# A change to a kernel

A Trainium2 kernel in raw Bass for eight cores. Each change is traced through the code before it is run; then its result is given, and at the end why.

## The inputs

From the reference program:

~~~python
D_MODEL = 1024
BATCH = 4
SEQ = 4096
DEPTH = 1
N_META = 16
D_MIX = D_MODEL
D_CONV = D_MIX // 2
D_SSM = D_MIX - D_CONV
CONV_WIDTH = 31
SSM_GROUP = 16
N_SSM_GROUPS = D_SSM // SSM_GROUP
SSM_STATE = 64
N_DIR = 2
D_FF = 4 * D_MODEL
D_IN_PROJ = 2 * D_CONV + D_SSM
DT_MIN = 1e-3
DT_MAX = 1e-1
NORM_EPS = 1e-5
def setup_inputs(seed: int = 0) -> dict:
    key = jax.random.key(seed)
    ks = jax.random.split(key, 24)
    f32 = jnp.float32
    def nrm(k, shape, scale):
        return jax.random.normal(k, shape, f32) * scale
    ssm_shape = (DEPTH, N_DIR, N_SSM_GROUPS, SSM_STATE)
    n_idx = jnp.arange(SSM_STATE, dtype=f32)
    return {
        'x': nrm(ks[0], (BATCH, SEQ, D_MODEL), 1.0),
        'meta_tokens': nrm(ks[1], (N_META, D_MODEL), 1.0),
        'norm_mix_g': 1.0 + nrm(ks[2], (DEPTH, D_MODEL), 0.01),
        'w_in': nrm(ks[3], (DEPTH, D_MODEL, D_IN_PROJ), D_MODEL ** -0.5),
        'conv_w': nrm(ks[4], (DEPTH, CONV_WIDTH, D_CONV), CONV_WIDTH ** -0.5),
        'conv_b': nrm(ks[5], (DEPTH, D_CONV), 0.01),
        'conv_ln_g': 1.0 + nrm(ks[6], (DEPTH, D_CONV), 0.01),
        'conv_ln_b': nrm(ks[7], (DEPTH, D_CONV), 0.01),
        'ssm_lam_re': -0.5 + nrm(ks[8], ssm_shape, 0.01),
        'ssm_lam_im': math.pi * n_idx + nrm(ks[9], ssm_shape, 0.01),
        'ssm_log_dt': jax.random.uniform(ks[10], (DEPTH, N_DIR, N_SSM_GROUPS), f32,
                                         math.log(DT_MIN), math.log(DT_MAX)),
        'ssm_b_re': nrm(ks[11], (DEPTH, N_DIR, N_SSM_GROUPS, SSM_STATE, SSM_GROUP), (2 * SSM_GROUP) ** -0.5),
        'ssm_b_im': nrm(ks[12], (DEPTH, N_DIR, N_SSM_GROUPS, SSM_STATE, SSM_GROUP), (2 * SSM_GROUP) ** -0.5),
        'ssm_c_re': nrm(ks[13], (DEPTH, N_DIR, N_SSM_GROUPS, SSM_GROUP, SSM_STATE), SSM_STATE ** -0.5),
        'ssm_c_im': nrm(ks[14], (DEPTH, N_DIR, N_SSM_GROUPS, SSM_GROUP, SSM_STATE), SSM_STATE ** -0.5),
        'ssm_d': nrm(ks[15], (DEPTH, D_SSM), 1.0),
        'ssm_glu_w': nrm(ks[16], (DEPTH, D_SSM, D_SSM), D_SSM ** -0.5),
        'ssm_glu_b': nrm(ks[17], (DEPTH, D_SSM), 0.01),
        'w_out': nrm(ks[18], (DEPTH, D_MIX, D_MODEL), D_MIX ** -0.5),
        'norm_ffn_g': 1.0 + nrm(ks[19], (DEPTH, D_MODEL), 0.01),
        'w_ff1': nrm(ks[20], (DEPTH, D_MODEL, D_FF), D_MODEL ** -0.5),
        'w_ff2': nrm(ks[21], (DEPTH, D_FF, D_MODEL), D_FF ** -0.5),
        'norm_final_g': 1.0 + nrm(ks[22], (D_MODEL,), 0.01),
    }
~~~

## The kernel

This version passes the check below. Parts that the changes do not touch are left out, as marked.

~~~python
import numpy as np
from contextlib import ExitStack
import concourse.bass as bass
import concourse.mybir as mybir
from concourse.bass_utils import run_bass_kernel_spmd
F32 = mybir.dt.float32
BF16 = mybir.dt.bfloat16
AF = mybir.ActivationFunctionType
ALU = mybir.AluOpType
class _Op:
    __slots__ = ("eng", "seq", "sigval", "dma", "sem", "target")
class Prog:
# ... lines 13 to 15 left out
        self.eng = {"pe": nc.tensor, "act": nc.scalar, "dve": nc.vector, "pool": nc.gpsimd, "sp": nc.sync}
# ... lines 17 to 103 left out
    def op(self, eng, fn, r=(), w=(), sig=True):
        deps = self._deps(r, w)
        o = _Op()
        o.eng = eng
        o.dma = False
        o.sem = None
        o.target = None
        for d in deps:
            self._wait_op(eng, d)
        ins = fn(self.eng[eng])
        self.eseq[eng] += 1
        o.seq = self.eseq[eng]
        if sig:
            self.ecnt[eng] += 1
            o.sigval = self.ecnt[eng]
            ins.then_inc(self.esem[eng], 1)
            self.esigs[eng].append((o.seq, o.sigval))
            if len(self.esigs[eng]) > 4096:
                del self.esigs[eng][:2048]
        else:
            o.sigval = None
        self._record(o, r, w)
        return o
    def dma(self, eng, out, in_, r=(), w=(), final=False):
        deps = self._deps(r, w)
        pool_ = self.dpool[eng]
        i = pool_[self.dnext[eng] % len(pool_)]
        self.dnext[eng] += 1
        if self.dlast[i] is not None:
            deps.append(self.dlast[i])
        for d in deps:
            self._wait_op(eng, d)
        o = _Op()
        o.eng = eng
        o.dma = True
        o.sem = self.dsems[i]
        self.dcum[i] += 16
        o.target = self.dcum[i]
        o.seq = None
        o.sigval = None
        self.eng[eng].dma_start(out=out, in_=in_).then_inc(o.sem, 16)
        self.dlast[i] = o
        self._record(o, r, w)
        if final:
            self.finals.append(o)
        return o
    def emit(self):
        for o in self.finals:
            self._wait_op("sp", o)
        self.root.close()
D = 1024
NOWN = 2048
LT = 4128
NU = 32
def _rows(dram, k0, s):
    return bass.AP(dram.tensor, (8 * k0 + s) * D, [[8 * D, 128], [1, D]])
def _build():
    nc = bass.Bass("TRN2", target_bir_lowering=False, dynamic_dma_scratch_size=4096)
    def din(name, shape):
        return nc.dram_tensor(name, list(shape), F32, kind="ExternalInput").ap()
# ... lines 164 to 180 left out
    out_d = nc.dram_tensor("out", [NOWN, D], F32, kind="ExternalOutput").ap()
# ... lines 182 to 184 left out
    P = Prog(nc)
    rec = [None]
    def op(eng, fn, r=(), w=(), sig=True):
        if rec[0] is None:
            P.op(eng, fn, r, w, sig)
        else:
            rec[0].append((eng, fn, r, w, sig))
# ... lines 192 to 196 left out
    pb = [P.ps("pb%d" % i, [128, 512], F32) for i in range(8)]
    pbk = ["pb%d" % i for i in range(8)]
    UF = 4224
    UO = UF + 16640
# ... lines 201 to 205 left out
    ZS = VV2 + 16384
    WIN = ZS + 33280
# ... lines 208 to 222 left out
    def sb(name, shape, dt, off):
        t = at(name, shape, dt, off)
        P.place(name, name, off, size(shape, dt))
        return t
    ident = sm("ident", [128, 128], BF16)
    pv = sm("pv", [128, 20], F32)
    lnv = sm("lnv", [128, 3, 32], F32)
    blk = sm("blk", [128, 128], F32)
    maskf = sm("maskf", [128, 16], F32)
    dcol = sm("dcol", [128, 8], F32)
    dmsk = sm("dmsk", [128, 8, 16], F32)
    epst = sm("epst", [128, 1], F32)
# ... lines 235 to 237 left out
    ss = [sm("ss%d" % i, [128, 4], F32) for i in range(4)]
# ... lines 239 to 241 left out
    pwre = sm("pwre", [128, 17, NU], F32)
    pwim = sm("pwim", [128, 17, NU], F32)
    pxre = sm("pxre", [128, 9, NU], F32)
    pximx = sm("pximx", [128, 9, NU, 2], F32)
    BBO = smp[0]
    bbar = sm("bbar", [128, NU, 2, 16], F32)
    bbf = sm("bbf", [128, NU * 32 + 16], BF16)
    CMO = smp[0]
# ... lines 250 to 261 left out
    winv = at("winv", [128, 8, 1024], BF16, WIN + 8192)
# ... lines 263 to 270 left out
    tiles = [("sp", 0, 0)] + [("far", b, q) for b in range(4) for q in range(4)] + \
# ... lines 272 to 293 left out
    def norm_sq(n):
        nr, xt, xk, z, zk, s4, sk = norm_bufs(n)
        op("act", lambda e: e.activation(z[:nr, :], xt[:nr, :], AF.Square, scale=1.0 / 32.0, accum_out=s4[:nr, 0:1]), r=[xk], w=[zk, sk])
    def norm_pow(n):
        nr, xt, xk, z, zk, s4, sk = norm_bufs(n)
        op("pool", lambda e: e.tensor_scalar(s4[:nr, 2:3], s4[:nr, 0:1], 1e-5, None, op0=ALU.add), r=[sk], w=[sk])
        op("pool", lambda e: e.tensor_tensor(s4[:nr, 1:2], s4[:nr, 2:3], mhalf[:nr, 0:1], op=ALU.pow), r=[sk, "mhalf"], w=[sk])
    def norm_z(n):
        nr, xt, xk, z, zk, s4, sk = norm_bufs(n)
# ... lines 303 to 328 left out
    def after(k, fn):
        due.setdefault(now[0] + k, []).append(fn)
    def tick():
        now[0] += 1
        for fn in due.pop(now[0], []):
            fn()
# ... lines 335 to 346 left out
    def special_put(full, group):
        fv = full[:].rearrange("p (c l) k -> p l c k", l=8)
# ... lines 349 to 392 left out
    def tt(eng, o, a, b_, o_, r, w):
        op(eng, lambda e: e.tensor_tensor(o, a, b_, op=o_), r=r, w=w)
    def small(o, a, b_, o_):
        tt("dve", o[0], a[0], b_[0], o_, [a[1], b_[1]], [o[1]])
    def lam_setup():
        lre, lim, ldt = [(lsa[:, q, :], "lsa") for q in range(3)]
        dt, are, th, rr, s, c, t1, t2, t3, a, sre, sim_ = [lt() for _ in range(12)]
        l1 = ((pwre[:, 1, :], "pwre"), (pwim[:, 1, :], "pwim"))
# ... lines 401 to 406 left out
        act(s, th, AF.Sin, scale=1.0 / 32.0)
        act(c, th, AF.Sin, scale=1.0 / 32.0, bias=hpi[:, 0:1])
        for _ in range(5):
# ... lines 410 to 413 left out
            small(c, t1, t2, ALU.subtract)
        op("dve", lambda e: e.memset(pwre[:, 0, :], 1.0), w=["pwre"])
        op("dve", lambda e: e.memset(pwim[:, 0, :], 0.0), w=["pwim"])
        small(l1[0], rr, c, ALU.mult)
        small(l1[1], rr, s, ALU.mult)
        op("dve", lambda e: e.tensor_scalar(a[0], l1[0][0], -1.0, None, op0=ALU.add), r=["pwre"], w=[a[1]])
        small(t1, a, lre, ALU.mult)
        small(t2, l1[1], lim, ALU.mult)
        small(sre, t1, t2, ALU.add)
        small(t1, l1[1], lre, ALU.mult)
        small(t2, a, lim, ALU.mult)
        small(sim_, t1, t2, ALU.subtract)
        small(t1, lre, lre, ALU.mult)
        small(t2, lim, lim, ALU.mult)
        small(t3, t1, t2, ALU.add)
        op("dve", lambda e: e.reciprocal(t3[0], t3[0]), r=[t3[1]], w=[t3[1]])
        small(sre, sre, t3, ALU.mult)
        small(sim_, sim_, t3, ALU.mult)
        s32 = sre[0].unsqueeze(2).to_broadcast([128, NU, 32])
        s16 = sim_[0].unsqueeze(2).to_broadcast([128, NU, 16])
# ... lines 434 to 438 left out
        tt("pool", bbar[:, :, 0, :], bt1[:, :, 0, :], bt2[:, :, 0, :], ALU.subtract, ["bt1", "bt2"], ["bbar"])
        tt("pool", bbar[:, :, 1, :], bt1[:, :, 1, :], bt2[:, :, 1, :], ALU.add, ["bt1", "bt2"], ["bbar"])
        op("pool", lambda e: e.memset(bbf[:, NU * 32:], 0.0), w=["bbf"])
        op("pool", lambda e: e.tensor_copy(bbf[:, 0:NU * 32], bbar[:].rearrange("p u r h -> p (u r h)")), r=["bbar"], w=["bbf"])
        op("pool", lambda e: e.tensor_scalar(cmat[:, :, 1, :], cmat[:, :, 1, :], -1.0, None, op0=ALU.mult), r=["cmat"], w=["cmat"])
        n = 1
        while n < 16:
            cmul("dve", pwre, pwim, 1, n, n)
            n *= 2
    pt1 = sb("pt1", [128, 8, NU], F32, UF + 2048)
    pt2 = sb("pt2", [128, 8, NU], F32, UF + 3072)
    def cmul(eng, re, im, k0, n, kf, dst=None):
        d0 = k0 + kf if dst is None else dst
        a_re, a_im = re[:, k0:k0 + n, :], im[:, k0:k0 + n, :]
        f_re = re[:, kf, :].unsqueeze(1).to_broadcast([128, n, NU])
        f_im = im[:, kf, :].unsqueeze(1).to_broadcast([128, n, NU])
        x1, x2 = pt1[:, 0:n, :], pt2[:, 0:n, :]
        tt(eng, x1, a_re, f_re, ALU.mult, ["pwre"], ["pt1"])
        tt(eng, x2, a_im, f_im, ALU.mult, ["pwim"], ["pt2"])
        tt(eng, re[:, d0:d0 + n, :], x1, x2, ALU.subtract, ["pt1", "pt2"], ["pwre"])
        tt(eng, x1, a_re, f_im, ALU.mult, ["pwre", "pwim"], ["pt1"])
        tt(eng, x2, a_im, f_re, ALU.mult, ["pwre", "pwim"], ["pt2"])
        tt(eng, im[:, d0:d0 + n, :], x1, x2, ALU.add, ["pt1", "pt2"], ["pwim"])
    ptx = [sb("ptx%d" % i, [128, 8, NU], F32, UO + 12288 + 1024 * i) for i in range(2)]
    pq_re = sb("pq_re", [128, 9, NU], F32, UO + 8192)
    pq_im = sb("pq_im", [128, 9, NU], F32, UO + 9344)
    def px_setup():
# ... lines 466 to 481 stand in the diff
        cm(2, 2, 0, 1)
        cm(4, 4, 0, 3)
        cm(8, 1, 7, 7)
        cm(8, 1, 8, 8)
        op(eng, lambda e: e.tensor_copy(pxre[:], pq_re[:]), r=["pq_re"], w=["pxre"])
        op(eng, lambda e: e.tensor_scalar(pximx[:, :, :, 0], pq_im[:], -1.0, None, op0=ALU.mult), r=["pq_im"], w=["pximx"])
        op(eng, lambda e: e.tensor_copy(pximx[:, :, :, 1], pq_im[:]), r=["pq_im"], w=["pximx"])
    wb = [at("wb%d" % d, [128, 2, 2, 16, 128], BF16, (WB2, WB1)[d]) for d in range(2)]
    for d in range(2):
        for m in range(2):
            for q in range(4):
                P.place("wb%d_%d_%d" % (d, m, q), "wb%d" % d, (WB2, WB1)[d], 16384)
    wt2 = [[sb("wt%d%d" % (k, r), [128, 8, 4, 16], F32, (UO, UF + 8704)[k] + 2048 * r) for r in range(2)] for k in range(2)]
    wsr = [[sb("wsr%d%d" % (k, i), [128, 4, 2, 8, 16], BF16, (UO, UF + 8704)[k] + 4096 + 2048 * (i if k == 0 else 0)) for i in range(2 - k)]
           for k in range(2)]
    wcnt = [0]
    pwb = [None]
    def wb_batch(d, m, q, st_):
# ... lines 500 to 505 left out
        if pwb[0] != (d, m):
            pwb[0] = (d, m)
            op("dve", lambda e: e.tensor_copy(pwv[:, 0], pwre[:, p0:p0 + 8, d::2]), r=["pwre"], w=["pb7a"])
            op("dve", lambda e: e.tensor_copy(pwv[:, 1], pwim[:, p0:p0 + 8, d::2]), r=["pwim"], w=["pb7a"])
        ks = slice(None, None, -1) if d == 0 else slice(0, 8)
        pre = pwv[:, 0, ks, 4 * q:4 * q + 4].unsqueeze(3).to_broadcast([128, 8, 4, 16])
        pim = pwv[:, 1, ks, 4 * q:4 * q + 4].unsqueeze(3).to_broadcast([128, 8, 4, 16])
        bb = [bbar[:, 8 * q + d:8 * q + d + 7:2, r, :].unsqueeze(1).to_broadcast([128, 8, 4, 16]) for r in range(2)]
# ... lines 514 to 518 left out
        for r in range(2):
            tt("dve", ws[:, :, r].rearrange("p a s h -> p s a h"), t1[r], wt2[st_][r][:], (ALU.subtract, ALU.add)[r],
               [pbk[2 + r], "wt%d%d" % (st_, r)], [wk])
        return (lambda: wb_rows(d, m, q, ws, wk)), wk
    def wb_rows(d, m, q, ws, wk):
# ... lines 524 to 532 left out
        op("act", lambda e: e.copy(dst, src), r=[pbk[bi]], w=["wb%d_%d_%d" % (d, m, q)])
    cw = at("cw", [128, NU, 2, 17, 16], BF16, CWO)
    for i in range(8):
        P.place("cw%d" % i, "cw", CWO + 8704 * (i % 4), 8704)
    ct = [(sb("cta%d" % k, [128, 4, 17, 16], F32, (VV1, UF, ZS + 7680)[k]), sb("ctb%d" % k, [128, 4, 17, 16], F32, (VV1, UF, ZS + 7680)[k] + 4352))
          for k in range(3)]
    def cw_quad(i, ri, eng, st_):
        d, us = i // 4, slice(8 * (i % 4) + i // 4, 8 * (i % 4) + i // 4 + 7, 2)
        ks = slice(0, 17) if d == 0 else slice(16, None, -1)
        shape = [128, 4, 17, 16]
        pre = pwre[:, ks, us].rearrange("p k u -> p u k").unsqueeze(3).to_broadcast(shape)
        pim = pwim[:, ks, us].rearrange("p k u -> p u k").unsqueeze(3).to_broadcast(shape)
        cc = [cmat[:, us, r, :].unsqueeze(2).to_broadcast(shape) for r in (ri, 1 - ri)]
        t1, t2 = ct[st_]
        k1, k2 = "cta%d" % st_, "ctb%d" % st_
        tt(eng, t1[:], pre, cc[0], ALU.mult, ["pwre", "cmat"], [k1])
        tt(eng, t2[:], pim, cc[1], ALU.mult, ["pwim", "cmat"], [k2])
        tt(eng, cw[:, us, ri], t1[:], t2[:], (ALU.add, ALU.subtract)[ri], [k1, k2], ["cw%d" % i])
# ... lines 551 to 604 left out
    def hstep(eng, x1, x2, dst, src, swp, jpow, nu, nb, rk, wk, tk, tab):
        pr, pi, kr, ki = tab(jpow)
        f_re = pr.unsqueeze(2).unsqueeze(3).to_broadcast([128, nu, 2, nb])
        f_im = pi.unsqueeze(3).to_broadcast([128, nu, 2, nb])
# ... lines 609 to 612 left out
    def far_reduce(u0, nu, x1t, x2t, tk, eng="dve"):
        fk = ["vf%d" % i for i in range(u0 // 2, (u0 + nu) // 2)]
        V4 = vf[:, u0:u0 + nu].rearrange("p u r (j b) -> p u r b j", j=8)
        def step(src, swp, dst, jpow, nb):
            x1 = x1t[:, 0:nu * 2 * nb].rearrange("p (u r b) -> p u r b", u=nu, r=2)
            x2 = x2t[:, 0:nu * 2 * nb].rearrange("p (u r b) -> p u r b", u=nu, r=2)
# ... lines 619 to 637 left out
    class Scan:
# ... lines 639 to 648 left out
        def local(self):
            nu, vk = self.nu, self.vk
            x1, x2 = [t[:, 0:nu * 32].rearrange("p (u r b) -> p u r b", u=nu, r=2) for t in (self.x1, self.x2)]
# ... lines 652 to 654 left out
        def carry(self):
# ... lines 656 to 658 left out
            x1, x2 = [t[:, 0:nu * 2].rearrange("p (u r) -> p u r", u=nu) for t in (self.x1, self.x2)]
# ... lines 660 to 666 left out
        def corr(self, sk, u0, u1):
            eng, nu, ck = self.eng, u1 - u0, self.ck
            vk = ["vo%d" % i for i in range(u0 // 2, u1 // 2)]
            x1, x2 = [t[:, 0:nu * 32].rearrange("p (u r b) -> p u r b", u=nu, r=2) for t in (self.x1, self.x2)]
# ... lines 671 to 673 left out
            for j in range(8):
                pr, pi, kr, ki = self.tab(j)
                f_re = pr[:, u0 - self.u0:u1 - self.u0].unsqueeze(2).unsqueeze(3).to_broadcast([128, nu, 2, 16])
                f_im = pi[:, u0 - self.u0:u1 - self.u0].unsqueeze(3).to_broadcast([128, nu, 2, 16])
# ... lines 678 to 691 left out
    def vg_chunk(kind, b, c, banks, between=None):
        n = 32 if kind == "sp" else 512
        for half in range(2):
            bi = banks[half]
            for k in range(8):
                op("pe", lambda e, k=k, bi=bi, half=half: e.matmul(
                    pb[bi][:, 0:n], winv[:, k, (1 - half) * 512 + c * 128:(1 - half) * 512 + (c + 1) * 128], zrhs(kind, b, k),
                    start=(k == 0), stop=(k == 7)),
                   r=["winv%d" % k] + zkeys(kind, b), w=[pbk[bi]], sig=(k == 7))
        gb, vb = banks
        op("act", lambda e: e.activation(sgt[:, 0:n], pb[gb][:, 0:n], AF.Sigmoid), r=[pbk[gb]], w=["sgt"])
        if between is not None:
            between()
        if kind == "sp":
            src = pb[vb][:, 0:32].rearrange("p (k s) -> p k s", k=4)
            sg_ = sgt[:, 0:32].rearrange("p (k s) -> p k s", k=4)
            dst = stsp[:, :, c, :].rearrange("p s k -> p k s")
            op("dve", lambda e: e.tensor_tensor(dst, src, sg_, op=ALU.mult), r=[pbk[vb], "sgt"], w=["stsp"])
            return
        op("dve", lambda e: e.tensor_tensor(usc[c % 2][:], pb[vb][:], sgt[:], op=ALU.mult), r=[pbk[vb], "sgt"], w=["usc%d" % (c % 2)])
        after(1, lambda: bounce_write("uc", usc[c % 2][:], "usc%d" % (c % 2), b, c))
    def uc_read(b):
        bounce_read("uc", uc[:, :, 2:258], "uc", b)
# ... lines 715 to 738 left out
    def strip_copy(i, bi):
# ... lines 740 to 743 left out
        tt("dve", dmsk[:, i, :], pb[bi][:, 240:256], dmsk[:, i, :], ALU.add, [pbk[bi], "dmsk", "rs%d" % i], ["dmsk"])
        tt("dve", dst[:, 240:256], pb[bi][:, 256:272], dmsk[:, i, :], ALU.add, [pbk[bi], "dmsk"], ["rs%d" % i])
    def strips_out():
        for j in range(4):
            for gi in range(2):
                P.dma("sp", bass.AP(srs, (2 * j + gi) * 16 * 496, [[496, 16], [8 * 16 * 496, 4], [1, 496]]),
                      rs[32 * j:32 * j + 16, gi::2, :], r=["rs%d" % i for i in range(gi, 8, 2)], w=["srs%d_%d" % (j, gi)])
    def kf_in():
        for s in range(8):
            P.dma("sp", kf[16 * s:16 * s + 16, :, :], bass.AP(srs, (7 - s) * 16, [[496, 16], [16 * 496, 32], [1, 384]]),
                  r=["srs%d_%d" % (j, gi) for j in range(4) for gi in range(2)], w=["kf_%d" % s])
    cwx = sb("cwx", [128, 32, 40], BF16, WB2 + 10240)
    cdb = [sb("cd%d" % i, [128, 4, 40, 16], BF16, WB2 + 5120 * i) for i in range(2)]
    def cd_gen(q, eng="dve"):
        i = q % 2
        for dg in range(4):
            mm, mkey = (mask_ps, "pb5") if eng == "dve" else (maskb[:], "maskb")
            mk = mm.unsqueeze(1).to_broadcast([128, 40, 16])
            wv = cwx[:, 4 * q + dg, :].unsqueeze(2).to_broadcast([128, 40, 16])
            tt(eng, cdb[i][:, dg], wv, mk, ALU.mult, ["cwx", mkey], ["cd%d" % i])
    yv = at("yv", [128, 32, 256], F32, ZS)
    for i in range(16):
        P.place("yv%d" % i, "yv", ZS + 2048 * i, 2048)
    ysq = [sb("ysq%d" % i, [128, 2, 256], F32, (SG, CMO)[i // 2] + 2048 * (i % 2)) for i in range(4)]
    def conv_pair(i, bi):
        q = i // 2
        for dg in range(2):
            g = 2 * i + dg
            for d in range(5):
                op("pe", lambda e, g=g, d=d, dg=dg: e.matmul(
                    pb[bi][:, 256 * dg:256 * dg + 256], cdb[q % 2][:, g % 4, 8 * d:8 * d + 8, :], uc[:, g, d:d + 256],
                    start=(d == 0), stop=(d == 4)),
                   r=["cd%d" % (q % 2)] + uck, w=[pbk[bi]], sig=(dg == 1 and d == 4))
        for dg in range(2):
            g = 2 * i + dg
            op("act", lambda e, g=g, dg=dg: e.activation(yv[:, g, :], pb[bi][:, 256 * dg:256 * dg + 256], AF.Identity, bias=lnv[:, 0, g:g + 1]),
               r=[pbk[bi], "lnv"], w=["yv%d" % i])
        op("act", lambda e: e.activation(ysq[i % 4][:], yv[:, 2 * i:2 * i + 2, :], AF.Square), r=["yv%d" % i], w=["ysq%d" % (i % 4)])
    def stat_pair(i, bm, bq):
        op("pe", lambda e: e.matmul(pb[bm][:], blk[:], yv[:, 2 * i:2 * i + 2, :], start=(i == 0), stop=(i == 15)),
           r=["blk", "yv%d" % i], w=[pbk[bm]], sig=True)
        op("pe", lambda e: e.matmul(pb[bq][:], blk[:], ysq[i % 4][:], start=(i == 0), stop=(i == 15)),
           r=["blk", "ysq%d" % (i % 4)], w=[pbk[bq]], sig=True)
    mean = sb("mean", [128, 256], F32, BBO)
    var = sb("var", [128, 256], F32, BBO + 1024)
    rstd = sb("rstd", [128, 256], F32, BBO + 2048)
    sil = at("sil", [128, 32, 256], BF16, UF)
    mixc = at("mixc", [128, 4, NOWN], BF16, WIN + 8192)
    mixs = at("mixs", [128, 4, NOWN], BF16, WB2)
    for c in range(4):
        P.place("sil%d" % c, "sil", UF + 4096 * c, 4096)
    def ln_stats(bm, bq):
        mp, rp = pb[4][:, 0:256], pb[5][:, 0:256]
        op("act", lambda e: e.copy(mean[:], pb[bm][:, 0:256]), r=[pbk[bm]], w=["mean"])
        tt("dve", mean[:], mean[:], pb[bm][:, 256:512], ALU.add, [pbk[bm], "mean"], ["mean"])
        tt("dve", var[:], mean[:], mean[:], ALU.mult, ["mean"], ["var"])
        tt("dve", var[:], pb[bq][:, 0:256], var[:], ALU.subtract, [pbk[bq], "var"], ["var"])
        tt("dve", var[:], var[:], pb[bq][:, 256:512], ALU.add, [pbk[bq], "var"], ["var"])
# ... lines 802 to 824 stand in the diff
    def back_read(name, c, dst, dkey):
        for gl in range(8):
            P.dma("sp", dst[16 * gl:16 * gl + 16, c, :].rearrange("p (t k) -> p t k", t=8),
                  bass.AP(scr[name], c * 128 * 2048 + gl * 128 * 256, [[256, 16], [16 * 256, 8], [1, 256]]),
                  r=["scr_%s%d" % (name, c)], w=["%s_%d" % (dkey, gl)])
    for c in range(4):
        for gl in range(8):
            P.place("mixc%d_%d" % (c, gl), "mixc", WIN + 8192 + 4096 * c, 4096, 16 * gl, 16 * gl + 16)
            P.place("mixs%d_%d" % (c, gl), "mixs", WB2 + 4096 * c, 4096, 16 * gl, 16 * gl + 16)
# ... lines 834 to 836 left out
    def ssm_out(pp0, banks, stk):
        def mm(gi, out, lhs, rhs, keys, first=False, last=False, k64=False):
            kw = dict(tile_position=(64 * gi, 0)) if k64 else {}
            op("pe", lambda e: e.matmul(out, lhs, rhs, start=first, stop=last, skip_group_check=True, **kw),
               r=keys, w=[pbk[banks[gi]]], sig=last)
# ... lines 842 to 868 left out
    gluw = sb("gluw", [128, 4, 512], BF16, UST)
    gsg = [sb("gsg%d" % i, [128, 512], F32, SG + 2048 * i) for i in range(2)]
    msk = [["mixs%d_%d" % (c, gl) for gl in range(8)] for c in range(4)]
    mck = [["mixc%d_%d" % (c, gl) for gl in range(8)] for c in range(4)]
# ... lines 873 to 878 left out
    def glu_post(b, banks):
        for m in range(4):
            i = m % 2
            op("act", lambda e, m=m, i=i: e.activation(gsg[i][:], pb[banks[m]][:], AF.Sigmoid, bias=pv[:, 16 + m:17 + m]),
               r=[pbk[banks[m]], "pv"], w=["gsg%d" % i])
            sl = mixs[:, m, b * 512:(b + 1) * 512]
            tt("dve", sl, sl, gsg[i][:], ALU.mult, ["gsg%d" % i, pbk[banks[3]]] + msk[m], ["mixg%d_%d" % (m, b)])
    wout = sb("wout", [128, 8, D], BF16, VV2)
    h = at("h", [128, 16, D], F32, UF)
# ... lines 888 to 892 left out
    zt2 = [sb("zt2_%d" % i, [128, D], BF16, ZS + 24576 + 2048 * i) for i in range(2)]
    sq2 = sb("sq2", [128, D], BF16, ZS + 28672)
    w1c = [sb("w1c%d" % i, [128, 8, 512], BF16, (WIN, ZS + 8192)[i]) for i in range(2)]
    w2c = [sb("w2c%d" % i, [128, 4, D], BF16, ZS + 16384 * i) for i in range(2)]
    w1v = w_ff1_d.rearrange("(k p) n -> p k n", p=128)
    w2v = w_ff2_d.rearrange("(c f p) n -> c p f n", f=4, p=128)
    OPB = [(0, 1), (2, 3), (6, 7)]
    def resid_load(t):
        P.dma("sp", h[:, t, :], _rows(xl, 2 + 128 * (t % 2), t // 2), w=["h%d" % t])
    def outproj(t):
        for half in range(2):
            pi_ = OPB[t % 3][half]
            for k in range(8):
                src = mixc if k < 4 else mixs
                keys = mck[k] if k < 4 else ["mixg%d_%d" % (k - 4, t // 4)]
                op("pe", lambda e, k=k, half=half, src=src: e.matmul(pb[pi_][:, :], src[:, k % 4, t * 128:(t + 1) * 128],
                                                                    wout[:, k, half * 512:(half + 1) * 512],
                                                                    start=(k == 0), stop=(k == 7)),
                   r=["wout"] + keys, w=[pbk[pi_]], sig=(k == 7))
    def resid_add(t):
        for half in range(2):
            pi_ = OPB[t % 3][half]
            sl = h[:, t, half * 512:(half + 1) * 512]
            tt("dve", sl, sl, pb[pi_][:, :], ALU.add, ["h%d" % t, pbk[pi_]], ["h%d" % t])
    def rms(t, junk_ap, jk):
        s4, sk = ss[t % 4], "ss%d" % (t % 4)
        op("act", lambda e: e.activation(junk_ap, h[:, t, :], AF.Square, accum_out=s4[:, 0:1]), r=["h%d" % t], w=[jk, sk])
        op("act", lambda e: e.activation(s4[:, 1:2], s4[:, 0:1], AF.Sqrt, bias=epst[:, 0:1], scale=1.0 / D), r=[sk, "epst"], w=[sk])
        op("dve", lambda e: e.reciprocal(s4[:, 2:3], s4[:, 1:2]), r=[sk], w=[sk])
        return s4, sk
    def norm2(t):
        s4, sk = rms(t, sq2[:], "sq2")
        op("act", lambda e: e.activation(zt2[t % 2][:], h[:, t, :], AF.Identity, scale=s4[:, 2:3]), r=["h%d" % t, sk], w=["zt2_%d" % (t % 2)])
    def trans2(t):
# ... lines 927 to 930 left out
               r=["zt2_%d" % (t % 2), "ident"], w=[pbk[bi]], sig=(k == 7))
        g3 = pv[:, 8:16].unsqueeze(2).to_broadcast([128, 8, 128])
        tt("dve", zf[:, :, t * 128:(t + 1) * 128], pbv.rearrange("p (k t) -> p k t", t=128), g3, ALU.mult, [pbk[bi], "pv"], ["zf%d" % t])
    hid = [sb("hid%d" % i, [128, 4, 512], BF16, (SG, UST)[i]) for i in range(2)]
    for i in range(2):
        for f in range(4):
            P.place("hid%d_%d" % (i, f), "hid%d" % i, (SG, UST)[i] + 1024 * f, 1024)
    rl = [sb("rl%d" % i, [128, 512], F32, PWO + 2048 * i) for i in range(2)]
    gfin = sb("gfin", [128, D], F32, CMO)
# ... lines 940 to 960 stand in the diff
            t = b * 4 + ti
            for half in range(2):
                pi_ = 4 + cnts["o"] % 4
                cnts["o"] += 1
                for f in range(4):
                    op("pe", lambda e, f=f, half=half: e.matmul(pb[pi_][:, :], hid[hb][:, f, ti * 128:(ti + 1) * 128],
                                                               w2c[fc % 2][:, f, half * 512:(half + 1) * 512],
                                                               start=(f == 0), stop=(f == 3)),
# ... lines 969 to 980 stand in the diff
        load(n)
    P.dma("sp", braw[:], b_d, w=["braw"])
    for k in range(0, 8, 2):
        P.dma("sp", wstu[:, k:k + 2, :], w_in_v[:, k:k + 2, 1024:1536], w=["wstu%d" % (k // 2)])
    P.dma("sp", cmat[:], c_d, w=["cmat"])
    P.dma("act", maskf[:], mask_d, w=["maskf"])
    P.dma("act", dcol[:], dcol_d, w=["dcol"])
    P.dma("pool", ident[:], ident_d, w=["ident"])
    op("pool", lambda e: e.memset(epst[:], 1e-5), w=["epst"])
    op("pool", lambda e: e.memset(mhalf[:], -0.5), w=["mhalf"])
    op("pool", lambda e: e.memset(hpi[:], float(np.pi / 2)), w=["hpi"])
    wstv = [at("wstv%d" % i, [128, 2, 1024], F32, WB2 + 8192 * i) for i in range(2)]
    for i in range(2):
# ... lines 994 to 1006 stand in the diff
        for g in got:
            bg.append((cost if g[0] == "dve" else 0, g, None))
    def pump(budget):
        while bg and budget > 0:
            c, g, fin = bg.pop(0)
            budget -= c
            while late and any(k == late[0][1] for k in g[3]):
                late.pop(0)[0]()
            P.op(*g)
            if fin is not None:
                late.append(fin)
    def winu_scale():
        for k in range(8):
            op("act", lambda e, k=k: e.activation(winu[:, k, :], wstu[:, k, :], AF.Identity, scale=pv[:, k:k + 1]),
               r=["wstu%d" % (k // 2), "pv"], w=["winu%d" % k])
    cq = []
    for g in recorded(lam_setup)[0]:
        if g[0] == "pool":
            cq.append(g)
# ... lines 1026 to 1036 left out
    vq = []
    nv = 0
    wb_list = [(1, m, q) for m in range(2) for q in range(4)] + [(0, m, q) for m in (1, 0) for q in range(4)]
    cw_list = [(i, ri) for i in (4, 5, 6, 7, 0, 1, 2, 3) for ri in range(2)]
    def cw_pump(cnt, st_):
        for _ in range(cnt):
            if not cq and cw_list:
                cq.extend(recorded(cw_quad, *cw_list.pop(0), "pool", st_)[0])
            if cq:
                P.op(*cq.pop(0))
    def do_wb(st_):
        d, m, q = wb_list.pop(0)
        got, fin = recorded(wb_batch, d, m, q, st_)
        for g in got:
            bg.append((690, g, fin if g is got[-1] else None))
    for n in range(NT):
# ... lines 1053 to 1060 left out
        while late:
            late.pop(0)[0]()
        if uq:
            kd, ub, c = uq.pop(0)
            u_chunk(kd, ub, c, "act")
        if n in (2, 3):
            for g in wuq[4 * (n - 2):4 * (n - 2) + 4]:
                P.op(*g)
        if n == 4:
            for c in range(4):
                u_chunk("sp", 0, c, "act")
        if kind != "sp" and q == 3:
# ... lines 1073 to 1093 stand in the diff
                if n in (20, 24):
                    while cq:
                        P.op(*cq.pop(0))
                else:
                    cw_pump(2 if n % 2 else 1, 0 if n < 20 else 2)
            if n < 24 and len(bg) < 4 and wb_list:
                do_wb(0)
            if 22 <= n < 26:
                for _ in range(2):
                    v_pair("far", nv, 6)
                    nv += 1
                if nv == 8:
                    push(far_tab, 100)
                    hst = far_reduce(0, 16, pb[2], pb[3], ("pb2", "pb3"))
                    for f in hst[:-1]:
                        push(f, 650)
            if n >= 26:
# ... lines 1111 to 1117 stand in the diff
    while uq:
        u_chunk(*uq.pop(0), "act")
        if wb_list and len(bg) < 4:
            do_wb(1)
        pump(2500)
        cw_pump(1, 1)
        tick()
    nv = 0
    while bg or late or wb_list or cw_list or cq or nv < 4:
        while late:
            late.pop(0)[0]()
# ... lines 1129 to 1137 stand in the diff
    hst[-1]()
    special_put(uo, "uo")
    for c in range(4):
        vg_chunk("sp", 0, c, (1, 5) if c % 2 else (0, 4))
    special_bounce("c")
    for i, v in enumerate(range(16)):
        v_pair("own", v, (2, 3, 6, 7)[i % 4], "act" if i % 2 else "dve")
    pst1 = at("pst1", [128, 448], F32, WB2 + 12800)
    pst2 = at("pst2", [128, 448], F32, WB2 + 14592)
# ... lines 1147 to 1151 left out
    P.dma("pool", cwx[:], cwx_d, w=["cwx"])
# ... lines 1153 to 1156 left out
    op("dve", lambda e: e.tensor_copy(pxi_ps, pximx[:, 0:8]), r=["pximx"], w=["pb4"])
    op("dve", lambda e: e.tensor_copy(pxr_ps, pxre[:, 0:8]), r=["pxre"], w=["pb5"])
    op("dve", lambda e: e.tensor_copy(mask_ps, maskf[:]), r=["maskf"], w=["pb5"])
    tmp = (pb[6], pb[7], "pb6", "pb7")
    sa, sb_, sab = Scan("dve", 0, 16, tmp, "cxa"), Scan("dve", 16, 20, tmp, "cxa"), Scan("dve", 0, 20, tmp, "cxa")
    dq = zipped([ops_of(sab.carry), ops_of(lambda: [cd_gen(0), cd_gen(1)])])
    dq = ops_of(sa.local) + ops_of(sb_.local) + dq
    corr = ops_of(lambda: sab.corr("st0", 0, 16)) + ops_of(lambda: sab.corr("st1", 16, 20))
    def vpump(n):
        for _ in range(n):
            if dq:
# ... lines 1168 to 1179 stand in the diff
    special_put(uc, "uc")
    strips_out()
    kf_in()
    vpump(1000)
    for i in range(16):
        if i % 2 == 0 and i >= 2 and i // 2 + 1 < 8:
            cd_gen(i // 2 + 1, ("dve", "pool")[i // 2 in (4, 6)])
        conv_pair(i, i % 2)
        if i >= 2:
            stat_pair(i - 2, 2, 3)
        for _ in range(8):
            if corr:
                P.op(*corr.pop(0))
        if i == 12:
            P.dma("pool", wout[:], w_out_d.rearrange("(k p) n -> p k n", p=128), w=["wout"])
            P.dma("pool", gluw[:], glu_w_d.rearrange("(k p) n -> p k n", p=128), w=["gluw"])
    stat_pair(14, 2, 3)
    stat_pair(15, 2, 3)
    def ys_out(i, banks):
        ssm_out(2 * i, banks, stk)
        if i % 2 == 1:
            c = i // 2
# ... lines 1202 to 1222 stand in the diff
        glu_post(b, [4 * (b % 2) + i for i in range(4)])
    for t in range(16):
        resid_load(t)
    P.dma("pool", w1c[0][:], w1v[:, :, 0:512], r=["mixc3_7"], w=["w1c0"])
    P.dma("pool", w2c[0][:], w2v[0], w=["w2c0"])
    outproj(0)
    outproj(1)
    resid_add(0)
    for t in range(16):
        norm2(t)
        if t + 1 < 16:
# ... lines 1234 to 1251 stand in the diff
    f32 = np.float32
    x = inp["x"][b]
    meta = inp["meta_tokens"]
    z16 = np.zeros((16, D), f32)
    if half == 0:
        xl = np.concatenate([meta, x, z16], axis=0)
        dirs = [0, 1]
        convw = inp["conv_w"][0]
    else:
# ... lines 1261 to 1266 left out
    pv = np.concatenate([col(inp["norm_mix_g"][0]), col(inp["norm_ffn_g"][0]), col(inp["ssm_glu_b"][0])], axis=1)
    lnv = np.stack([np.tile(inp[k][0].reshape(32, 16).T, (8, 1)) for k in ("conv_b", "conv_ln_g", "conv_ln_b")], axis=1)
    dsk = inp["ssm_d"][0].reshape(4, 4, 2, 16)
    dcol = np.zeros((4, 32, 8), f32)
    dcol[:, 0:16, :] = dsk.transpose(1, 3, 0, 2).reshape(4, 16, 8)
# ... lines 1272 to 1286 left out
    out = {
# ... lines 1288 to 1293 left out
        "pv": pv,
        "lnv": lnv,
        "dcol": dcol.reshape(128, 8),
        "cwx": cwx.reshape(128, 32, 40),
        "gfin": inp["norm_final_g"],
# ... lines 1299 to 1322 left out
~~~

## The check

Each version is built for the chip and then run in the instruction-level simulator with its race detector on. The run must end, and the outputs must be finite and agree with the reference within bounds. A version can fail by a data race, a semaphore race, a deadlock, NaN or inf, wrong values, a read of memory that it has not written, or a refusal by the build. The simulator fills memory that was never written with NaN and refuses most reads of bytes that still belong to an earlier tile.

## Change 1, to the kernel above

~~~diff
--- before.py
+++ after.py
@@ -466,16 +466,19 @@
         eng = "dve"
         def cm(d, n, a, f, last=False):
             a_re, a_im = pq_re[:, a:a + n, :], pq_im[:, a:a + n, :]
-            f_re = pq_re[:, f, :].unsqueeze(1).to_broadcast([128, n, NU])
-            f_im = pq_im[:, f, :].unsqueeze(1).to_broadcast([128, n, NU])
-            x1, x2 = ptx[0][:, 0:n, :], ptx[1][:, 0:n, :]
-            tt(eng, x1, a_re, f_re, ALU.mult, ["pq_re"], ["ptx0"])
-            tt(eng, x2, a_im, f_im, ALU.mult, ["pq_im"], ["ptx1"])
-            yr, yi = (ptx[0][:, 4:4 + n, :], ptx[1][:, 4:4 + n, :])
-            tt(eng, yr, a_re, f_im, ALU.mult, ["pq_re", "pq_im"], ["ptx0"])
-            tt(eng, yi, a_im, f_re, ALU.mult, ["pq_re", "pq_im"], ["ptx1"])
-            tt(eng, pq_re[:, d:d + n, :], x1, x2, ALU.subtract, ["ptx0", "ptx1"], ["pq_re"])
-            tt(eng, pq_im[:, d:d + n, :], yr, yi, ALU.add, ["ptx0", "ptx1"], ["pq_im"])
+            fv = pb[2][:, 256:320].rearrange("p (r u) -> p r u", r=2)
+            op(eng, lambda e: e.tensor_copy(fv[:, 0], pq_re[:, f, :]), r=["pq_re"], w=["pb2"])
+            op(eng, lambda e: e.tensor_copy(fv[:, 1], pq_im[:, f, :]), r=["pq_im"], w=["pb2"])
+            f_re = fv[:, 0].unsqueeze(1).to_broadcast([128, n, NU])
+            f_im = fv[:, 1].unsqueeze(1).to_broadcast([128, n, NU])
+            x1, yr = [pb[2][:, 128 * j:128 * j + 32 * n].rearrange("p (k u) -> p k u", u=NU) for j in range(2)]
+            x2, yi = ptx[0][:, 0:n, :], ptx[1][:, 0:n, :]
+            tt(eng, x1, a_re, f_re, ALU.mult, ["pq_re", "pb2"], ["pb2"])
+            tt(eng, x2, a_im, f_im, ALU.mult, ["pq_im", "pb2"], ["ptx0"])
+            tt(eng, yr, a_re, f_im, ALU.mult, ["pq_re", "pb2"], ["pb2"])
+            tt(eng, yi, a_im, f_re, ALU.mult, ["pq_im", "pb2"], ["ptx1"])
+            tt(eng, pq_re[:, d:d + n, :], x1, x2, ALU.subtract, ["pb2", "ptx0"], ["pq_re"])
+            tt(eng, pq_im[:, d:d + n, :], yr, yi, ALU.add, ["pb2", "ptx1"], ["pq_im"])
         op(eng, lambda e: e.tensor_copy(pq_re[:, 0, :], pwre[:, 16, :]), r=["pwre"], w=["pq_re"])
         op(eng, lambda e: e.tensor_copy(pq_im[:, 0, :], pwim[:, 16, :]), r=["pwim"], w=["pq_im"])
         cm(1, 1, 0, 0)
@@ -802,23 +805,21 @@
         op("act", lambda e: e.activation(var[:], var[:], AF.Sqrt, bias=epst[:, 0:1]), r=["var", "epst"], w=["var"])
         op("dve", lambda e: e.tensor_copy(mp, mean[:]), r=["mean"], w=["pb4"])
         op("dve", lambda e: e.reciprocal(rp, var[:]), r=["var"], w=["pb5"])
-    def ln_norm(i):
+    def ln_sub(i):
         yk = "yv%d" % i
         y2 = yv[:, 2 * i:2 * i + 2, :]
-        if i % 3 == 2:
-            m2 = mean[:].unsqueeze(1).to_broadcast([128, 2, 256])
-            tt("pool", y2, y2, m2, ALU.subtract, [yk, "mean"], [yk])
-        else:
-            m2 = pb[4][:, 0:256].unsqueeze(1).to_broadcast([128, 2, 256])
-            tt("dve", y2, y2, m2, ALU.subtract, [yk, "pb4"], [yk])
+        m2 = pb[4][:, 0:256].unsqueeze(1).to_broadcast([128, 2, 256])
+        tt("dve", y2, y2, m2, ALU.subtract, [yk, "pb4"], [yk])
+    def ln_mul(i):
+        yk = "yv%d" % i
+        y2 = yv[:, 2 * i:2 * i + 2, :]
         r2 = pb[5][:, 0:256].unsqueeze(1).to_broadcast([128, 2, 256])
         tt("dve", y2, y2, r2, ALU.mult, [yk, "pb5"], [yk])
+        for g in (2 * i, 2 * i + 1):
+            op("pool", lambda e, g=g: e.tensor_scalar(yv[:, g, :], yv[:, g, :], lnv[:, 1, g:g + 1], lnv[:, 2, g:g + 1], op0=ALU.mult, op1=ALU.add),
+               r=[yk, "lnv"], w=[yk])
     def ln_silu(i):
-        yk = "yv%d" % i
-        for dg in range(2):
-            g = 2 * i + dg
-            op("act", lambda e, g=g: e.activation(sil[:, g, :], yv[:, g, :], AF.Silu, bias=lnv[:, 2, g:g + 1], scale=lnv[:, 1, g:g + 1]),
-               r=[yk, "lnv"], w=["sil%d" % (g // 8)])
+        op("act", lambda e: e.activation(sil[:, 2 * i:2 * i + 2, :], yv[:, 2 * i:2 * i + 2, :], AF.Silu), r=["yv%d" % i], w=["sil%d" % (i // 4)])
     def back_write(name, src, skey, c):
         P.dma("sp", bass.AP(scr[name], c * 128 * 2048, [[256, 128], [128 * 256, 8], [1, 256]]), src[:, 8 * c:8 * c + 8, :],
               r=[skey], w=["scr_%s%d" % (name, c)])
@@ -940,21 +941,25 @@
     def load_w(fc):
         P.dma("pool", w1c[fc % 2][:], w1v[:, :, fc * 512:(fc + 1) * 512], w=["w1c%d" % (fc % 2)])
         P.dma("pool", w2c[fc % 2][:], w2v[fc], w=["w2c%d" % (fc % 2)])
-    cnts = {"h": 0, "o": 0}
+    cnts = {"h": 2, "o": 0}
     def ffn_hidden(step):
-        fc, b = step // 4, step % 4
-        hb = step % 2
         for f in range(4):
-            pi_ = cnts["h"] % 4
-            rb = cnts["h"] % 2
-            cnts["h"] += 1
+            hidden_mm(step, f)
+            hidden_act(step, f)
+    def hidden_mm(step, f):
+            fc, b = step // 4, step % 4
+            pi_ = (2 + 4 * step + f) % 4
             for k in range(8):
                 op("pe", lambda e, k=k, f=f: e.matmul(pb[pi_][:, :], w1c[fc % 2][:, k, f * 128:(f + 1) * 128],
                                                      zf[:, k, b * 512:(b + 1) * 512], start=(k == 0), stop=(k == 7)),
                    r=["w1c%d" % (fc % 2)] + ["zf%d" % (b * 4 + i) for i in range(4)], w=[pbk[pi_]], sig=(k == 7))
+    def hidden_act(step, f):
+            hb = step % 2
+            pi_ = (2 + 4 * step + f) % 4
+            rb = f % 2
             op("act", lambda e: e.activation(rl[rb][:], pb[pi_][:, :], AF.Relu), r=[pbk[pi_]], w=["rl%d" % rb])
             tt("pool", hid[hb][:, f, :], rl[rb][:], rl[rb][:], ALU.mult, ["rl%d" % rb], ["hid%d_%d" % (hb, f)])
-    def ffn_out(step):
+    def ffn_out(step, each=None):
         fc, b = step // 4, step % 4
         hb = step % 2
         for ti in range(4):
@@ -969,12 +974,30 @@
                        r=["w2c%d" % (fc % 2)] + ["hid%d_%d" % (hb, i) for i in range(4)], w=[pbk[pi_]], sig=(f == 3))
                 sl = h[:, t, half * 512:(half + 1) * 512]
                 tt("dve", sl, sl, pb[pi_][:, :], ALU.add, ["h%d" % t, pbk[pi_]], ["h%d" % t])
+                if each is not None:
+                    each(t, half)
+    def final_sq(t, half):
+        s4, sk = ss[t % 4], "ss%d" % (t % 4)
+        if t < 15:
+            if half == 1:
+                op("act", lambda e: e.activation(sq2[:], h[:, t, :], AF.Square, accum_out=s4[:, 0:1]), r=["h%d" % t], w=["sq2", sk])
+        else:
+            op("act", lambda e: e.activation(sq2[:, 0:512], h[:, t, half * 512:(half + 1) * 512], AF.Square, accum_out=s4[:, 3 * half:3 * half + 1]),
+               r=["h%d" % t], w=["sq2", sk])
+            if half == 1:
+                tt("dve", s4[:, 0:1], s4[:, 0:1], s4[:, 3:4], ALU.add, [sk], [sk])
+        if half == 1:
+            op("act", lambda e: e.activation(s4[:, 1:2], s4[:, 0:1], AF.Sqrt, bias=epst[:, 0:1], scale=1.0 / D), r=[sk, "epst"], w=[sk])
     def final_norm(t):
-        s4, sk = rms(t, sq2[:], "sq2")
-        op("dve", lambda e: e.scalar_tensor_tensor(h[:, t, :], h[:, t, :], s4[:, 2:3], gfin[:], op0=ALU.mult, op1=ALU.mult),
-           r=["h%d" % t, sk, "gfin"], w=["h%d" % t])
-        P.dma("sp", bass.AP(out_d.tensor, (8 * 128 * (t % 2) + t // 2) * D, [[8 * D, 128], [1, D]]), h[:, t, :], r=["h%d" % t],
-              w=["out%d" % t], final=True)
+        s4, sk = ss[t % 4], "ss%d" % (t % 4)
+        op("dve", lambda e: e.reciprocal(s4[:, 2:3], s4[:, 1:2]), r=[sk], w=[sk])
+        for i in range(1 if t < 15 else 2):
+            cs = slice(0, D) if t < 15 else slice(512 * i, 512 * i + 512)
+            keys = ["h%d" % t] + (["hx%d" % i] if t == 15 else [])
+            op("dve", lambda e: e.scalar_tensor_tensor(h[:, t, cs], h[:, t, cs], s4[:, 2:3], gfin[:, cs], op0=ALU.mult, op1=ALU.mult),
+               r=["h%d" % t, sk, "gfin"], w=[("h%d" % t) if t < 15 else "hx%d" % i])
+            P.dma(("sp", "act")[i], bass.AP(out_d.tensor, (8 * 128 * (t % 2) + t // 2) * D + cs.start, [[8 * D, 128], [1, cs.stop - cs.start]]),
+                  h[:, t, cs], r=keys, w=["out%d_%d" % (t, i)], final=True)
     P.dma("act", lsa[:], lam_d, w=["lsa"])
     P.dma("act", pv[:], pv_d, w=["pv"])
     for n in range(4):
@@ -994,13 +1017,14 @@
         P.place("wstv%d" % i, "wstv", WB2 + 8192 * i, 8192)
     def winv_load(i):
         P.dma("sp", wstv[i % 2][:], w_in_v[:, 2 * i:2 * i + 2, 0:1024], w=["wstv%d" % (i % 2)])
+    WVS = (8, 9, 11, 12, 14, 15, 16, 17)
     def winv_scale(k):
-        op("dve", lambda e: e.tensor_scalar(winv[:, k, :], wstv[k // 2 % 2][:, k % 2, :], pv[:, k:k + 1], None, op0=ALU.mult),
+        op("act", lambda e: e.activation(winv[:, k, :], wstv[k // 2 % 2][:, k % 2, :], AF.Identity, scale=pv[:, k:k + 1]),
            r=["wstv%d" % (k // 2 % 2), "pv"], w=["winv%d" % k])
     def misc():
         op("dve", lambda e: e.tensor_copy(maskb[:], maskf[:]), r=["maskf"], w=["maskb"])
-        for i in range(8):
-            tt("dve", dmsk[:, i, :], maskf[:], dcol[:, i:i + 1].to_broadcast([128, 16]), ALU.mult, ["maskf", "dcol"], ["dmsk"])
+        tt("dve", dmsk[:], maskf[:].unsqueeze(1).to_broadcast([128, 8, 16]), dcol[:].unsqueeze(2).to_broadcast([128, 8, 16]),
+           ALU.mult, ["maskf", "dcol"], ["dmsk"])
     bg = []
     def push(fn, cost):
         got, _ = recorded(fn)
@@ -1073,21 +1097,20 @@
             uq += [(kind, b, c) for c in range(4)]
             if kind == "own":
                 vq += [(kind, b, c) for c in range(4)]
-        if n == 17:
+        if n == 12:
             push(px_setup, 350)
             push(misc, 100)
+        if n in WVS:
+            winv_scale(WVS.index(n))
         if n == 12:
             P.dma("sp", lnv[:], lnv_d, w=["lnv"])
             P.dma("sp", blk[:], blk_d, w=["blk"])
         if n < 17:
-            if n in (4, 5, 9, 10):
-                winv_load((4, 5, 9, 10).index(n))
-            if n in (7, 8, 12, 13):
-                for k in range(2):
-                    winv_scale(2 * (7, 8, 12, 13).index(n) + k)
-            if n >= 5 and wb_list and len(bg) < 4 and (len(wb_list) > 8 or n > 13):
+            if n in (4, 7, 10, 13):
+                winv_load((n - 4) // 3)
+            if n >= 5 and wb_list and len(bg) < 4 and len(wb_list) > 8:
                 do_wb(0)
-            pump(1500 if n in (7, 8, 12, 13) else 2900 if n % 2 == 0 else 3600)
+            pump(3600 if n % 2 == 0 else 4300)
             cw_pump(2 if n < 5 or n % 2 else 1, 0)
         else:
             if n < 25:
@@ -1111,7 +1134,7 @@
                 cw_pump(2 if n % 2 else 1, 1)
             if n >= 26 and len(bg) < 4 and wb_list:
                 do_wb(1)
-            pump(3600 if n < 26 else 4800)
+            pump(4300)
         if n + 2 < NT:
             norm_pow(n + 2)
         tick()
@@ -1129,9 +1152,10 @@
         if wb_list and len(bg) < 4:
             do_wb(1)
         if vq and nv < 4:
-            vg_chunk(*vq.pop(0), (1, 5))
+            vg_chunk(*vq.pop(0), (1, 5), lambda: pump(3500))
+        else:
+            pump(3500)
         nv += 1
-        pump(3500)
         cw_pump(2, 1)
         tick()
     tick()
@@ -1168,12 +1192,16 @@
                 P.op(*dq.pop(0))
     nb = 0
     while vq:
+        if nb == 0:
+            uc_read(0)
+        kb = vq[0]
         vg_chunk(*vq.pop(0), ((0, 1), (2, 3))[nb % 2], lambda: vpump(10))
         nb += 1
+        if kb[2] == 3:
+            after(2, lambda b=kb[1]: uc_read(b))
         tick()
     tick()
-    for b in range(4):
-        uc_read(b)
+    tick()
     for i in range(4):
         strip_set(i, (2, 3) if i % 2 == 0 else (0, 1))
         vpump(6)
@@ -1202,21 +1230,24 @@
             back_write("ys", gs, "gs%d" % c, c)
             if c > 0:
                 back_read("ys", c - 1, mixs, "mixs%d" % (c - 1))
+    ln_stats(2, 3)
     for i in range(4):
-        ys_out(i, (0, 1))
-    ln_stats(2, 3)
+        ln_sub(i)
     for i in range(16):
-        ln_norm(i)
-    ob = (0, 1, 6, 7)
-    for i in range(4, 8):
-        ys_out(i, (ob[2 * (i % 2)], ob[2 * (i % 2) + 1]))
+        ln_mul(i)
+        if i + 4 < 16:
+            ln_sub(i + 4)
+    def yc_out(c):
+        for i in range(4 * c, 4 * c + 4):
+            ln_silu(i)
+        back_write("yc", sil, "sil%d" % c, c)
+        if c > 0:
+            back_read("yc", c - 1, mixc, "mixc%d" % (c - 1))
+    for i in range(8):
+        ys_out(i, (0, 1) if i % 2 == 0 else (6, 7))
     back_read("ys", 3, mixs, "mixs3")
-    for i in range(16):
-        ln_silu(i)
-        if i % 4 == 3:
-            back_write("yc", sil, "sil%d" % (i // 4), i // 4)
-            if i > 3:
-                back_read("yc", i // 4 - 1, mixc, "mixc%d" % (i // 4 - 1))
+    for c in range(4):
+        yc_out(c)
     back_read("yc", 3, mixc, "mixc3")
     for b in range(4):
         glu_mm(b, [4 * (b % 2) + i for i in range(4)])
@@ -1234,18 +1265,28 @@
             resid_add(t + 1)
         if t + 2 < 16:
             outproj(t + 2)
+        else:
+            hidden_mm(0, 2 * (t - 14))
+            hidden_mm(0, 2 * (t - 14) + 1)
         trans2(t)
     P.dma("sp", gfin[:], gfin_d.partition_broadcast(128), w=["gfin"])
-    ffn_hidden(0)
+    for f in range(4):
+        hidden_act(0, f)
+    pend = []
+    def each(t, half):
+        final_sq(t, half)
+        if half == 1:
+            pend.append(t)
+            if len(pend) > 2:
+                final_norm(pend.pop(0))
     for step in range(32):
         if step % 4 == 0 and step // 4 + 1 < 8:
             load_w(step // 4 + 1)
         if step + 1 < 32:
             ffn_hidden(step + 1)
-        ffn_out(step)
-        if step >= 28:
-            for ti in range(4):
-                final_norm((step - 28) * 4 + ti)
+        ffn_out(step, each if step >= 28 else None)
+    for t in pend:
+        final_norm(t)
     P.emit()
     return nc
 def _core_inputs(inp, b, half):
~~~

### Trace

1. The diff, hunk by hunk.
 - `px_setup.cm`: factors and two products move to bank 2 (`fv` columns 256:320, `x1` 0:32n, `yr` 128:128+32n); `x2`, `yi` use `ptx0`, `ptx1`.
 - `ln_norm` splits into `ln_sub`, `ln_mul` (with a Pool scale and shift) and a wider `ln_silu`.
 - `ffn_hidden` splits into `hidden_mm`, `hidden_act`; banks `(2+4*step+f)%4`, `rl` by `f%2`.
 - `ffn_out` takes `each`; `final_sq` and `final_norm` are new, with tile 15 in halves under keys `hx0`, `hx1`.
 - `winv_scale` goes to ACT at `WVS`; `misc` builds `dmsk` in one op; loads at n = 4, 7, 10, 13; `px_setup` at n = 12; pump budgets change.
 - `vg_chunk` gets a `pump` between; `uc_read` moves into the `vq` loop; `ln_stats` and the LN precede `ys_out`; `hidden_mm(0, ..)` moves into the t = 14, 15 trips; the last steps use `pend`.

2. `cm`, shapes and operands. For n = 4, `x1` is columns 0:128, `yr` 128:256, `fv` 256:320, disjoint inside a 512-column fp32 bank. `tt(eng, x1, a_re, f_re, ...)` has one PSUM input and one SBUF input; `pq_re = x1 - x2` likewise reads PSUM once. The Trainium skill's PSUM page says a second PSUM tensor input on VectorE reads as zeros; no op here has two. All PSUM writes are fp32. The in-place `cm(8, 1, 8, 8)` reads `a_re`, `a_im` into all four products before either `pq` write, so squaring is intact. Algebra: re = re·re − im·im, im = re·f_im + im·f_re. Correct.

3. Does something else overwrite bank 2 between two queued `px` ops? They sit in `bg`, a FIFO, and `wb_batch` products live in the same banks (`pbk[2 + r]` in its reads) and also span pumps over the tile loop. Since those are in the same queue, `px` ops and `wb` ops do not interleave. `far_reduce` uses `pb[2]` through the same queue from n = 25. Any engine crossing is ordered by key `pb2`.

4. `px_setup` at n = 12 rather than 17: are its inputs ready and its bytes free? `pwre[:, 16, :]` comes from `cmul` with n = 8, kf = 8 (9..16) in `lam_setup`; where its DVE ops are issued is left out, but `wb_batch` from n = 5 reads the whole `pwre` range. `pq_re` starts at UO+8192, after `wsr` ends at UO+4096+2·2048 = UO+8192; `ptx` starts at UO+12288. No overlap.

5. Are the eight d = 1 `wb` batches done before `v_pair("far", ...)` at n = 22? At 690 a step, 3600 or 4300 pumps 6 or 7 ops, about one batch of six per trip. From n = 5 that gives seven by n = 11. At n = 12 about 45 `px` ops at 350 block `do_wb`; 11 to 13 go each trip, ending about n = 16. The eighth batch then enters at n = 16 or 17, five trips before n = 22. The margin holds.

6. `winv` staging. Load 0 (n = 4) is read at n = 8, 9; load 2 (n = 10) reuses `wstv0` after them. Load 1 (n = 7) is read at 11, 12; load 3 (n = 13) reuses `wstv1`. Load 2 is read at 14, 15; load 3 at 16, 17. `wstv` shares WB2 with `wb0`: could a d = 0 batch land before the n = 17 scale? `len(wb_list) > 8` bars d = 0 for n < 17, and at n = 17 `winv_scale` stands ahead of `do_wb`. Closed.

7. `misc`: `maskf` as [128, 8, 16] by broadcast on dim 1, `dcol` on dim 2; both inputs are loaded at the start. Equal to the old eight products.

8. `pump` inside `vg_chunk`, with the value still in bank 5 until the DVE multiply: can a late `wb_rows` take bank 1 or 5? Its bank `bi` is in left-out lines; nothing printed shows a clash. The queue's printed banks are 2, 3 and 7.

9. `uc_read`. The tail loop runs `vg_chunk` for nv = 0..3, which are chunks (own, 0, 0..3); each write is `after(1)` and the trip's own `tick` fires it. So `uc_read(0)` at nb = 0 follows all four writes. For b = 1: chunk 3 registers the write at now+1 and the read at now+2, so two ticks order them. For b = 3 the loop tick writes and the next `tick()` reads, before `special_put(uc, ...)`. Are the `uc` bytes in use earlier? Its offset is left out; temporaries `ct[1]` and `wt2[1]` at UF are finished by the tail loop's `cw_list` and `wb_list` conditions.

10. LN. `ln_stats(2, 3)` follows `stat_pair(15, 2, 3)`. `mean`, `var`, `rstd` use 3072 bytes of `bbar`, which only `wb_batch` is seen to read. `ln_sub` for 0..3 then `ln_mul(i)`, `ln_sub(i + 4)` cover all 16 once. Pool computes y·lnv[1] + lnv[2], the old scale and bias, all SBUF operands; it never touches PSUM. `ln_silu(i)` writes groups 2i, 2i+1 under `sil%d % (i // 4)`, which matches 8 groups per c. `back_write` follows its four `ln_silu`. `ys_out` uses banks 0, 1, 6, 7 after `pb4`, `pb5` have been read.

11. Hoisted hidden matmuls. At t = 14, f = 0, 1 use banks 2, 3: `outproj(13)` (13%3 = 1) was drained by `resid_add(13)` at t = 12. At t = 15, f = 2, 3 use banks 0, 1: `outproj(15)` was drained by `resid_add(15)` at t = 14. `zf0..3` were written by `trans2(0..3)`. `hidden_act(0, f)` recomputes the same banks 2, 3, 0, 1. Step 1 starts at (2+4)%4 = 2 after those reads are keyed. Output banks 4..7 stay disjoint.

12. `final_sq`. Tiles t, t−1, t−2 are pending with four `ss` buffers; `final_norm(11)` precedes tile 15's use of `ss3`. For t = 15 the partial sums go to columns 0 and 3 of a [128, 4] tile and are added before Sqrt. `sq2` at ZS+28672 is clear of `w2c1`, which ends at ZS+24576.

13. `final_norm(15)` writes `h` in place under `hx0`, `hx1`, so no direct wait on ACT's Square reads of `h15`. Is that a race? The reciprocal reads `sk`, last written by Sqrt, which read the sum that DVE made from both Squares' `sk`. Thus both Squares are complete before the DVE write. Each DMA names `h15` and its own `hx`, its bytes are one half, and offset `+ cs.start` with run 512 matches. Unplaced keys such as `out%d` already exist. `finals` collects both DMAs.

14. Forecast: no fault is found. The riskiest new access is the in-place write under `hx0`, closed by the reciprocal's read of `sk`; the residual doubt is the unseen bank of `wb_rows` under the new `pump`, and the unseen offset of `uc`. The change should pass.

Verdict before the run: it passes the check (chance of passing: 81 in 100).

### Result

The version passed the check. It also gave the right result on a Trainium2 chip.

## Why change 1 passed

A near version was refused by the build:

~~~text
AssertionError: tensor_tensor: in0 and in1 cannot both be in PSUM; an instruction reads at most one non-scalar input from PSUM (copy one to SBUF first)
  line 1117, in _build: pump(3600 if n % 2 == 0 else 4300)
  line 1043, in pump: P.op(*g)
  line 113, in op: ins = fn(self.eng[eng])
  line 394, in <lambda>: op(eng, lambda e: e.tensor_tensor(o, a, b_, op=o_), r=r, w=w)
~~~

From that version to this one (the hunks that bear on the fault; one other is left out):

~~~diff
--- before.py
+++ after.py
@@ -460,30 +460,26 @@
         tt(eng, x2, a_im, f_re, ALU.mult, ["pwre", "pwim"], ["pt2"])
         tt(eng, im[:, d0:d0 + n, :], x1, x2, ALU.add, ["pt1", "pt2"], ["pwim"])
-    pq_re = pb[2][:, 0:288].rearrange("p (k u) -> p k u", u=NU)
-    pq_im = pb[3][:, 0:288].rearrange("p (k u) -> p k u", u=NU)
-    ptx = [pb[2 + i][:, 288:416].rearrange("p (k u) -> p k u", u=NU) for i in range(2)]
-    pty = [pb[2 + i][:, 416:448].rearrange("p (k u) -> p k u", u=NU) for i in range(2)]
+    ptx = [sb("ptx%d" % i, [128, 8, NU], F32, UO + 12288 + 1024 * i) for i in range(2)]
+    pq_re = sb("pq_re", [128, 9, NU], F32, UO + 8192)
+    pq_im = sb("pq_im", [128, 9, NU], F32, UO + 9344)
     def px_setup():
         eng = "dve"
         def cm(d, n, a, f, last=False):
             a_re, a_im = pq_re[:, a:a + n, :], pq_im[:, a:a + n, :]
-            f_re = pq_re[:, f, :].unsqueeze(1).to_broadcast([128, n, NU])
-            f_im = pq_im[:, f, :].unsqueeze(1).to_broadcast([128, n, NU])
-            x1, x2 = ptx[0][:, 0:n, :], ptx[1][:, 0:n, :]
-            ks = ["pb2", "pb3"]
-            tt(eng, x1, a_re, f_re, ALU.mult, ks, ["pb2"])
-            tt(eng, x2, a_im, f_im, ALU.mult, ks, ["pb3"])
-            if n > 1:
-                tt(eng, pq_re[:, d:d + n, :], x1, x2, ALU.subtract, ks, ["pb2"])
-                yr, yi = x1, x2
-            else:
-                yr, yi = pty[0][:], pty[1][:]
-            tt(eng, yr, a_re, f_im, ALU.mult, ks, ["pb2"])
-            tt(eng, yi, a_im, f_re, ALU.mult, ks, ["pb3"])
-            if n == 1:
-                tt(eng, pq_re[:, d:d + n, :], x1, x2, ALU.subtract, ks, ["pb2"])
-            tt(eng, pq_im[:, d:d + n, :], yr, yi, ALU.add, ks, ["pb3"])
-        op(eng, lambda e: e.tensor_copy(pq_re[:, 0, :], pwre[:, 16, :]), r=["pwre"], w=["pb2"])
-        op(eng, lambda e: e.tensor_copy(pq_im[:, 0, :], pwim[:, 16, :]), r=["pwim"], w=["pb3"])
+            fv = pb[2][:, 256:320].rearrange("p (r u) -> p r u", r=2)
+            op(eng, lambda e: e.tensor_copy(fv[:, 0], pq_re[:, f, :]), r=["pq_re"], w=["pb2"])
+            op(eng, lambda e: e.tensor_copy(fv[:, 1], pq_im[:, f, :]), r=["pq_im"], w=["pb2"])
+            f_re = fv[:, 0].unsqueeze(1).to_broadcast([128, n, NU])
+            f_im = fv[:, 1].unsqueeze(1).to_broadcast([128, n, NU])
+            x1, yr = [pb[2][:, 128 * j:128 * j + 32 * n].rearrange("p (k u) -> p k u", u=NU) for j in range(2)]
+            x2, yi = ptx[0][:, 0:n, :], ptx[1][:, 0:n, :]
+            tt(eng, x1, a_re, f_re, ALU.mult, ["pq_re", "pb2"], ["pb2"])
+            tt(eng, x2, a_im, f_im, ALU.mult, ["pq_im", "pb2"], ["ptx0"])
+            tt(eng, yr, a_re, f_im, ALU.mult, ["pq_re", "pb2"], ["pb2"])
+            tt(eng, yi, a_im, f_re, ALU.mult, ["pq_im", "pb2"], ["ptx1"])
+            tt(eng, pq_re[:, d:d + n, :], x1, x2, ALU.subtract, ["pb2", "ptx0"], ["pq_re"])
+            tt(eng, pq_im[:, d:d + n, :], yr, yi, ALU.add, ["pb2", "ptx1"], ["pq_im"])
+        op(eng, lambda e: e.tensor_copy(pq_re[:, 0, :], pwre[:, 16, :]), r=["pwre"], w=["pq_re"])
+        op(eng, lambda e: e.tensor_copy(pq_im[:, 0, :], pwim[:, 16, :]), r=["pwim"], w=["pq_im"])
         cm(1, 1, 0, 0)
         cm(2, 2, 0, 1)
@@ -491,7 +487,7 @@
         cm(8, 1, 7, 7)
         cm(8, 1, 8, 8)
-        op(eng, lambda e: e.tensor_copy(pxre[:], pq_re[:]), r=["pb2"], w=["pxre"])
-        op(eng, lambda e: e.tensor_scalar(pximx[:, :, :, 0], pq_im[:], -1.0, None, op0=ALU.mult), r=["pb3"], w=["pximx"])
-        op(eng, lambda e: e.tensor_copy(pximx[:, :, :, 1], pq_im[:]), r=["pb3"], w=["pximx"])
+        op(eng, lambda e: e.tensor_copy(pxre[:], pq_re[:]), r=["pq_re"], w=["pxre"])
+        op(eng, lambda e: e.tensor_scalar(pximx[:, :, :, 0], pq_im[:], -1.0, None, op0=ALU.mult), r=["pq_im"], w=["pximx"])
+        op(eng, lambda e: e.tensor_copy(pximx[:, :, :, 1], pq_im[:]), r=["pq_im"], w=["pximx"])
     wb = [at("wb%d" % d, [128, 2, 2, 16, 128], BF16, (WB2, WB1)[d]) for d in range(2)]
     for d in range(2):
~~~

The rule comes from the message and from the Trainium skill's PSUM page: a VectorE instruction takes at most one tensor input from PSUM. The page adds that the chip reads the second as zeros with no error; the builder asserts instead.

The place most exposed is `cm` in `px_setup`, which puts factors and two products in `pb[2]`. What keeps it legal is that `pq_re` and `pq_im` are `sb(...)` tensors and that each pair is split. `x1` multiplies SBUF `a_re` by PSUM `f_re`. `pq_re` subtracts `x2` in `ptx[0]` (SBUF) from `x1` in PSUM, and `pq_im` adds `yr` in PSUM to `yi` in `ptx[1]`. No `tt` there has two PSUM inputs.

The near version made `pq_re` a view of `pb[2]`, `pq_im` one of `pb[3]`, and kept `ptx` and `pty` in those banks. So `a_re` and `f_re` both lay in `pb[2]`. The refusal comes through `pump(3600 if n % 2 == 0 else 4300)`, where queued ops are issued. The message does not name the pair; the first product of `cm(1, 1, 0, 0)` is the likely one. The keys on the closing copies changed with the storage, from `pb2`, `pb3` to `pq_re`, `pq_im`.

The trace in hindsight. Step 2 decided it: every `cm` operand was placed in SBUF or PSUM and the one-PSUM-input rule applied.

Step 1 is false in "`final_sq` and `final_norm` are new": only `final_sq` is new; `final_norm` stood before the change and is rewritten.

Step 4 is false in "reads the whole `pwre` range": `wb_batch` copies `pwre[:, p0:p0 + 8, d::2]`, 8 of 17 slices for each `(d, m)`, so the two `m` values of one `d` reach at most 16.

Step 10 is false in "which only `wb_batch` is seen to read": `lam_setup` also reads `bbar`, in its copy into `bbf`.

None of these slips changes the end. Step 5's batch of six ops and step 9's block order in `vq` rest on left-out lines, as do step 8's bank of `wb_rows` and step 9's offset of `uc`. The pass settles those last two doubts for this version.

To carry over. When temporaries of a chain of VectorE `tensor_tensor` ops move into PSUM, list the memory of both inputs of every op, the combining subtract and add included, and check that at most one is in PSUM.
